# A change to a kernel

A Trainium2 kernel in raw Bass. Each change is traced through the code before it is run; then its result is given, and at the end why.

## The inputs

From the reference program:

~~~python
D_MODEL = 1024
BATCH = 1
SEQ = 256
DEPTH = 2
N_EVEN = (DEPTH + 1) // 2
N_ODD = DEPTH // 2
SB_HEADS = 8
SB_HEAD_DIM = 64
SB_WIDTH = SB_HEADS * SB_HEAD_DIM
Q_BLOCK = 128
CONV_WIDTH = D_MODEL // 2
CONV_KERNEL = 31
EVEN_IN = 3 * SB_WIDTH + 2 * CONV_WIDTH
EVEN_MIX = SB_WIDTH + CONV_WIDTH
POOL_WINDOWS = (2, 4, 8, 16)
POOL_GROUP = D_MODEL // len(POOL_WINDOWS)
N_EXPERTS = 64
TOP_K = 8
N_GROUPS = 8
TOPK_GROUPS = 4
EXPERT_FF = 256
SHARED_FF = 256
ROUTED_SCALE = 2.5
MOE_BLOCK = 256
EPS = 1e-6
kernel_name = "hybrid_sb_conformer_pool_moe_adaln"
_drawn_inputs = setup_inputs
def setup_inputs(seed: int = 0) -> dict:
    key = jax.random.key(seed)
    ks = jax.random.split(key, 26)
    f32 = jnp.float32
    D = D_MODEL
    nrm = lambda k, shape, fan: jax.random.normal(k, shape, f32) * (fan ** -0.5)
    rnd = lambda k, shape, s: s * jax.random.normal(k, shape, f32)
    return {
        "x": jax.random.normal(ks[0], (BATCH, SEQ, D), f32),
        "c": jax.random.normal(ks[1], (BATCH, D), f32),
        "ada_w": rnd(ks[2], (DEPTH, D, 6 * D), 0.01),
        "ada_b": rnd(ks[3], (DEPTH, 6 * D), 0.02),
        "norm1_g": 1.0 + rnd(ks[4], (DEPTH, D), 0.05),
        "norm2_g": 1.0 + rnd(ks[5], (DEPTH, D), 0.05),
        "ev_w_in": nrm(ks[6], (N_EVEN, D, EVEN_IN), D),
        "ev_dw_w": nrm(ks[7], (N_EVEN, CONV_KERNEL, 1, CONV_WIDTH), CONV_KERNEL),
        "ev_dw_b": rnd(ks[8], (N_EVEN, CONV_WIDTH), 0.02),
        "ev_ln_g": 1.0 + rnd(ks[9], (N_EVEN, CONV_WIDTH), 0.05),
        "ev_ln_b": rnd(ks[10], (N_EVEN, CONV_WIDTH), 0.02),
        "ev_w_out": nrm(ks[11], (N_EVEN, EVEN_MIX, D), EVEN_MIX),
        "od_w_in": nrm(ks[12], (N_ODD, D, D), D),
        "od_w_grp": nrm(ks[13], (N_ODD, len(POOL_WINDOWS), POOL_GROUP, POOL_GROUP), POOL_GROUP),
        "od_scale": 1.0 + rnd(ks[14], (N_ODD, D), 0.1),
        "od_w_out": nrm(ks[15], (N_ODD, D, D), D),
        "moe_w_router": nrm(ks[16], (DEPTH, D, N_EXPERTS), D),
        "moe_bias": rnd(ks[17], (DEPTH, N_EXPERTS), 0.01),
        "moe_w1": nrm(ks[18], (DEPTH, N_EXPERTS, D, EXPERT_FF), D),
        "moe_w3": nrm(ks[19], (DEPTH, N_EXPERTS, D, EXPERT_FF), D),
        "moe_w2": nrm(ks[20], (DEPTH, N_EXPERTS, EXPERT_FF, D), EXPERT_FF),
        "sh_w1": nrm(ks[21], (DEPTH, D, SHARED_FF), D),
        "sh_w3": nrm(ks[22], (DEPTH, D, SHARED_FF), D),
        "sh_w2": nrm(ks[23], (DEPTH, SHARED_FF, D), SHARED_FF),
        "final_g": 1.0 + rnd(ks[24], (D,), 0.05),
    }
def setup_inputs(seed=0):
    import zlib
    import numpy as np
    out = dict(_drawn_inputs(seed))
    spreads = {}
    factors = {'norm1_g': 2.785, 'ev_dw_b': 5.718, 'ev_ln_g': 4.267, 'ev_ln_b': 19.397}
    for name, (base, spread) in spreads.items():
        noise = np.random.default_rng([zlib.crc32(name.encode()), seed]).standard_normal(out[name].shape)
        drawn = base * np.exp(spread * noise) if base else spread * noise
        out[name] = __import__('jax').numpy.asarray(drawn.astype(out[name].dtype))
    for name, factor in factors.items():
        out[name] = (out[name] * factor).astype(out[name].dtype)
    return out
~~~

## The kernel

This version passes the check below. Parts that the changes do not touch are left out, as marked.

~~~python
from contextlib import ExitStack
import concourse.bass as bass
from concourse import mybir
F32 = mybir.dt.float32
F32R = mybir.dt.float32r
I32 = mybir.dt.int32
ALU = mybir.AluOpType
ACT = mybir.ActivationFunctionType
AX_X = mybir.AxisListType.X
P = 128
D = 1024
T = 256
TC = T // P
KD = D // P
HEADS, DH = 8, 64
SBW = HEADS * DH
CW = D // 2
TAPS = 31
PADC = TAPS - 1
MC = CW // P
WINDOWS = (2, 4, 8, 16)
PADP = 16
E = 64
GROUPS, PER = 8, 8
TOPG = 4
FF = 256
ROUTED_SCALE = 2.5
EPS = 1e-6
BIG = 1e30
BLK = 64
NBLK = T // BLK
PAIRS = E // 2
ADA = 6 * D
UNIT = 2048
NSLOT = 12
UC = UNIT // KD
ADAC = ADA // PAIRS
HB = 256
TW = P + 4
LOG0 = 23
LIST = 64
GW = 2 * P
V_C, V_G1, V_G2, V_OS, V_DW, V_DB, V_LG, V_LB, V_N = 0, 8, 24, 40, 48, 172, 176, 180, 184
class Chain:
    def __init__(self, eng, sem):
        self.eng, self.sem, self.n = eng, sem, 0
    def step(self, ins):
        ins.then_inc(self.sem, 1)
        self.n += 1
        return self.n
    def wait(self, upto=None):
        self.eng.wait_ge(self.sem, self.n if upto is None else upto)
def trunk(nc, x_d, vec_d, ada_w, ada_b, ev_w_in, ev_w_out, od_w_in, od_w_grp, od_w_out,
          w_router, moe_bias, w1, w3, w2, s1, s3, s2, final_g, out_d):
    with ExitStack() as ctx:
        def sb(name, shape, dt=F32, where=ctx):
            return where.enter_context(nc.sbuf_tensor(name, shape, dt))
        def sem(name):
            return ctx.enter_context(nc.semaphore(name))
        PS = ctx.enter_context(nc.psum_tensor("PS", [P, 8, 512], F32))
        ring = sb("ring", [P, NSLOT, UNIT])
# ... lines 62 to 70 left out
        scl = sb("scl", [P, 2, KD])
        shf = sb("shf", [P, 2, KD])
# ... lines 73 to 76 left out
        before = sb("before", [P, P])
        ones = sb("ones", [P, P])
        slotno = sb("slotno", [P, E])
        idcol = sb("idcol", [P, 2, 4])
# ... lines 81 to 97 left out
        up = sb("up", [P, KD, PADP + T], where=mixer)
# ... lines 99 to 103 left out
        xh = sb("xh", [P, TC, KD, P], F32R)
        xl = sb("xl", [P, TC, KD, P], F32R)
# ... lines 106 to 109 left out
        xg = [xn[:].rearrange("p b (k s) -> p (b k) s", s=GW), xg1[:]]
        hot = sb("hot", [P, 2, TC, GW], F32R)
        idw = sb("idw", [P, 2, TC, TW], F32R)
        hotT = sb("hotT", [P, TC, TW], F32R)
        wslot = sb("wslot", [P, 1])
        hid = sb("hid", [P, FF])
        hidT = sb("hidT", [P, 2, P])
        yh = sb("yh", [P, D], F32R)
        yl = sb("yl", [P, D], F32R)
# ... lines 119 to 125 left out
        wsp = sb("wsp", [P, TC, 2, E], F32R)
# ... lines 127 to 134 left out
        where = sb("where", [P, TC, 1 + NBLK * E])
        need = sb("need", [P, 8])
        rank = sb("rank", [P, 4])
        pick = sb("pick", [P, 3, LIST])
        ctlf = sb("ctlf", [P, 2 * LIST + 1])
        ctl = sb("ctl", [P, 2 * LIST + 1], I32)
# ... lines 141 to 204 left out
        list_filled = sem("list_filled")
# ... lines 206 to 226 left out
                self.slotw_ready = sem(f"{tag}_slotw_ready")
                self.scattered = sem(f"{tag}_scattered")
        main = [Flow(f"main{l}") for l in range(2)]
        more = [Flow(f"more{l}") for l in range(2)]
        more_up_free = [sem(f"more{l}_up_free") for l in range(2)]
        more_down_free = [sem(f"more{l}_down_free") for l in range(2)]
        more_landed = [[sem(f"more{l}_landed{s}") for s in range(3)] for l in range(2)]
        PIECES = ([("gate", m) for m in range(4)] + [("val", m) for m in range(4)]
                  + [("v", i) for i in range(4)] + [("k", m) for m in range(4)] + [("q", m) for m in range(4)])
        NACT_EVEN = 16
        ADA_FOLDS = [0, 2, 4, 6] + list(range(8, 16))
        ADA_ROWS = [1, 3, 5, 7] + list(range(16, 24))
# ... lines 239 to 246 left out
        occupant = [None] * NSLOT
# ... lines 248 to 262 left out
        for l, units in enumerate((even_units, odd_units)):
# ... lines 264 to 274 left out
            rows.append(before_experts)
            for s in range(NSLOT):
                uses[s] += PAIRS // 2
                occupant[s] = "more" if s < 3 else (main[l].down_filled, PAIRS - 1 if s < 6 else PAIRS)
        def unit_source(unit):
            kind, l, i = unit
            if kind == "ada":
                return ada_w[l].rearrange("(p k) n -> p k n", k=KD)[:, :, i * UC:(i + 1) * UC]
            if kind == "in":
                w = ev_w_in if l == 0 else od_w_in
                return w.rearrange("(p k) n -> p k n", k=KD)[:, :, i * UC:(i + 1) * UC]
            if kind == "out":
                w = ev_w_out if l == 0 else od_w_out
                return w.rearrange("(i r p) n -> i p r n", r=2, p=P)[i]
            if kind == "grp":
                return od_w_grp.rearrange("g (r p) n -> p (g r) n", p=P)
            return (s1, s3, s2)[i][l].rearrange("(p k) n -> p (k n)", p=P)
        def slot_view(s, rows):
            return ring[:, s, :].rearrange("p (k n) -> p k n", k=rows)
        def piece_bank(i):
            return PS[:, (0, 1, 5, 6)[i % 4], 0:T]
        block = ctx.enter_context(nc.Block())
        @block.sync
        def _(sp):
            sp.dma_start(x[:], x_d.rearrange("(c p) d -> p c d", p=P)).then_inc(x_landed, 16)
            last_trips = []
            def wait_occupant(who):
                if who == "more":
                    sp.wait_ge(more[0].down_filled, last_trips[0])
                elif who is not None:
                    sp.wait_ge(*who)
            PAIR_ORDER = ((0, 0), (0, 1), (1, 0), (1, 1), (0, 2), (1, 2))
            def load_pair(l, par, it=None, prev=None):
                f = main[l]
                for hf, i in PAIR_ORDER:
                    s = 6 * par + 3 * hf + i
                    if it is None:
                        wait_occupant(prev[s])
                        e = 2 * par + hf
                    else:
                        e = it * 4 + (2 * par + hf)
                        sp.wait_ge(f.up_filled if i < 2 else f.down_filled, it * 2 + (par - 1))
                    sp.dma_start(ring[:, s, :],
                                 (w1, w3, w2)[i][l, bass.ds(e, 1)].rearrange("o (p k) n -> p (o k n)", p=P)
                                 ).then_inc(landed[s], 16)
            def load_ada_next(pair, par, first):
                if not first:
                    sp.wait_ge(adab_used, pair - 1)
                sp.dma_start(adab[par].rearrange("p (k n) -> p k n", k=KD),
                             ada_w[1].rearrange("(p k) n -> p k n", k=KD)[:, :, bass.ds(pair * ADAC, ADAC)]
                             ).then_inc(adab_landed[par], 16)
            for l in range(2):
# ... lines 327 to 350 left out
                        load_pair(l, par, it)
                        if l == 0:
                            load_ada_next(it * 2 + par, par, False)
                f = main[l]
                sp.wait_ge(ctl_ready, l + 1)
                trips = sp.value_load(ctl[0:1, 0:1], min_val=1, max_val=LIST)
                last_trips.append(trips)
                with sp.Fori(0, trips) as i:
                    e = sp.value_load(ctl[0:1, bass.ds(i + (1 + LIST), 1)], min_val=0, max_val=E - 1)
                    for n, w in enumerate((w1, w3, w2)):
                        if n != 1:
                            sp.wait_ge((more_up_free if n == 0 else more_down_free)[l], i + 1)
                        sp.dma_start(ring[:, n, :], w[l, bass.ds(e, 1)].rearrange("o (p k) n -> p (o k n)", p=P)
                                     ).then_inc(more_landed[l][n], 16)
            sp.wait_ge(stored, 16 * TC)
        @block.gpsimd
        def _(pool):
            made = [0]
            def const(ins):
                ins.then_inc(pool_const, 1)
                made[0] += 1
                pool.wait_ge(pool_const, made[0])
            def put(dst, cmp, base, pattern, mult, fill=0.0):
                const(nc.gpsimd.affine_select(out=dst, in_=dst, compare_op=cmp, fill=fill, base=base,
                                              pattern=pattern, channel_multiplier=mult))
# ... lines 376 to 411 left out
        def _(act):
            SMALL = 4
# ... lines 414 to 421 left out
            def square_sums(n):
                if n == 0:
                    act.wait_ge(x_landed, 16)
                for c in range(TC):
                    ins = nc.scalar.activation(xn[:, c, :], x[:, c, :], ACT.Square, scale=float(D) ** -0.5,
                                               accum_out=stat[:, c:c + 1])
                    own.step(ins)
                own.wait()
                nc.scalar.activation(stat[:, 2:4], stat[:, 0:2], ACT.Sqrt, bias=eps[:, 0:1]).then_inc(rms_ready, 1)
            def modulate(n):
                if n == 0:
                    act.wait_ge(params_ready, 1)
                else:
                    act.wait_ge(params_ready, n + 1)
                for k in range(KD):
                    act.wait_ge(xT_filled, KD * n + 2 * (k // 2) + 2)
                    nc.scalar.activation(hT[:, k, :], PS[:, k // 2, (k % 2) * HB:(k % 2) * HB + HB], ACT.Identity,
                                         scale=scl[:, n % 2, k:k + 1], bias=shf[:, n % 2, k:k + 1]
                                         ).then_inc(hT_ready, 1)
            def copy_gates(l):
                for g in range(2):
                    act.wait_ge(gate_filled, 2 * l + g + 1)
                    nc.scalar.copy(gates[:, g, :].rearrange("p (b n) -> p b n", b=2), PS[:, 5:7, :]
                                   ).then_inc(gate_ready, 1)
# ... lines 446 to 490 left out
            def gather_out(f, filled, gp, part):
                act.wait_ge(f.gather_filled, filled)
                for k in range(2 * part, 2 * part + 2):
                    ins = nc.scalar.activation(xg[gp][:, k, :], PS[:, 7, (k % 2) * GW:(k % 2 + 1) * GW],
                                               ACT.Identity, scale=scl[:, 1, k:k + 1], bias=shf[:, 1, k:k + 1])
                ins.then_inc(f.gather_taken, 1)
            def silu(f, pr, rows=P):
                act.wait_ge(f.up_filled, pr + (f.base + 1))
                nc.scalar.activation(hid[0:rows, :], PS[0:rows, 6, 0:FF], ACT.Silu).then_inc(f.silu_ready, 1)
            def turn_out(f, pr):
                act.wait_ge(f.turn_filled, pr + (f.base + 1))
                nc.scalar.copy(hotT[:], PS[:, 7, :].rearrange("p (c n) -> p c n", c=TC)[:, :, 0:TW]
                               ).then_inc(f.turn_taken, 1)
            def y_high(f, pr, rows=P):
                act.wait_ge(f.down_filled, pr + (f.base + 1))
                act.wait_ge(f.slotw_ready, pr + (f.base + 1))
                nc.scalar.activation(yh[0:rows, :].rearrange("p (b n) -> p b n", b=2), PS[0:rows, 4:6, :], ACT.Copy,
                                     scale=wslot[0:rows, 0:1]).then_inc(f.y_high, 1)
            def moe(l):
                square_sums(2 * l + 1)
                modulate(2 * l + 1)
                act.wait_ge(logits_filled, l + 1)
                nc.scalar.activation(sc[:], PS[:, 6, 0:TC * E].rearrange("p (c e) -> p c e", c=TC), ACT.Sigmoid
                                     ).then_inc(scores_ready, 1)
                act.wait_ge(shared_filled, l + 1)
                nc.scalar.activation(shs, PS[:, 4, :], ACT.Silu).then_inc(shared_silu, 1)
                f = main[l]
                for part in range(4):
                    gather_out(f, part + 1, 0, part)
                def pair(pr, n, more_to_come=True):
                    silu(f, pr)
                    if more_to_come:
                        for h in range(2):
                            gather_out(f, pr * 2 + (5 + h), 1 - n // 2, 2 * (n % 2) + h)
                    turn_out(f, pr)
                    y_high(f, pr)
                with act.Fori(0, PAIRS // 4 - 1) as it:
                    for n in range(4):
                        pair(it * 4 + n, n)
                for n in range(4):
                    pair(PAIRS - 4 + n, n, n < 2)
                g = more[l]
                act.wait_ge(ctl_ready, l + 1)
                trips = act.value_load(ctl[0:1, 0:1], min_val=1, max_val=LIST)
                with act.Fori(0, trips) as i:
                    act.wait_ge(g.gather_filled, i + 1)
                    for k in range(KD):
                        ins = nc.scalar.activation(xg[0][:, k, 0:BLK], PS[:, 7, k * BLK:(k + 1) * BLK], ACT.Identity,
                                                   scale=scl[:, 1, k:k + 1], bias=shf[:, 1, k:k + 1])
                    ins.then_inc(g.gather_taken, 1)
                    silu(g, i, BLK)
                    turn_out(g, i)
                    y_high(g, i, BLK)
            copy_gates(0)
            act.wait_ge(xn_ready, 2)
            moe(0)
# ... lines 547 to 567 left out
        def _(dve):
            own = Chain(dve, dve_step)
            V = nc.vector
# ... lines 571 to 616 left out
            def residual(l, which):
                dve.wait_ge(gate_ready, 2 * l + which + 1)
                for c in range(TC):
                    for h in range(2):
                        b = 2 * c + h
                        if which == 0:
                            dve.wait_ge(out_filled, 4 * l + b + 1)
                        cols = slice(h * 512, (h + 1) * 512)
                        own.step(V.tensor_tensor(xn[:, c, cols], PS[:, b, :], gates[:, which, cols], ALU.mult))
                for c in range(TC):
                    for h in range(2):
                        cols = slice(h * 512, (h + 1) * 512)
                        own.wait(own.n if (c, h) == (1, 1) else own.n - 3 + 2 * c + h)
                        ins = V.tensor_tensor(x[:, c, cols], x[:, c, cols], xn[:, c, cols], ALU.add)
                ins.then_inc(xn_ready, 1)
# ... lines 632 to 700 left out
            def block_list(l):
# ... lines 702 to 718 left out
                    ins = V.tensor_scalar(pick[0:E, b, :], slotno[0:E, :], rank[0:E, b:b + 1], None, ALU.is_equal)
                ins.then_inc(pick_ready, 1)
                dve.wait_ge(list_filled, l + 1)
                own.step(V.tensor_reduce(ctlf[0:1, 0:1], PS[0:1, 4, 256:259], AX_X, ALU.add))
                own.wait()
                own.step(V.tensor_scalar(ctl[0:1, 0:1], ctlf[0:1, 0:1], 1.0, None, ALU.max))
                V.tensor_copy(ctl[0:1, 1:1 + 2 * LIST], PS[0:1, 4, 8:8 + 2 * LIST]).then_inc(ctl_ready, 1)
            def one_hot(pr, n):
                for c in range(TC):
                    for hf in range(2):
                        o = (n % 2) * P + hf * BLK
                        ins = V.tensor_scalar(hot[:, n // 2, c, o:o + BLK], slotno[:],
                                              where[:, c, bass.ds(pr * 2 + (1 + hf), 1)], None, ALU.is_equal)
                return ins
# ... lines 733 to 735 left out
                                        wsp[:, c, :, bass.ds(pr * 2, 2)].bitcast(F32))
                return ins
            def one_hot_more(f, i):
                code = dve.value_load(ctl[0:1, bass.ds(i + 1, 1)], min_val=0, max_val=NBLK * E)
                e = dve.value_load(ctl[0:1, bass.ds(i + (1 + LIST), 1)], min_val=0, max_val=E - 1)
                for c in range(TC):
                    V.tensor_scalar(hot[:, 0, c, 0:BLK], slotno[:], where[:, c, bass.ds(code, 1)], None, ALU.is_equal)
                for c in range(TC):
                    ins = V.tensor_copy(idw[:, 0, c, P:TW].rearrange("p (s e) -> p s e", s=2)[:, :, 0:1],
                                        wsp[:, c, :, bass.ds(e, 1)].bitcast(F32))
                ins.then_inc(f.hot_ready, 1)
            def hidden(f, pr, rows=P):
                dve.wait_ge(f.silu_ready, pr + (f.base + 1))
                V.tensor_tensor(hid[0:rows, :], PS[0:rows, 6, FF:2 * FF], hid[0:rows, :], ALU.mult
                                ).then_inc(f.hidden_ready, 1)
                dve.wait_ge(f.hidT_filled, pr + (f.base + 1))
                V.tensor_copy(hidT[:, :, 0:rows], PS[:, 6, 0:2 * P].rearrange("p (m s) -> p m s", m=2)[:, :, 0:rows]
                              ).then_inc(f.hidT_taken, 1)
            def slot_weights(f, pr, halves=2):
                dve.wait_ge(f.turn_taken, pr + (f.base + 1))
                for hf in range(halves):
                    rows = slice(hf * BLK, (hf + 1) * BLK)
                    parts = hotT[rows, :, P + hf:TW:2].bitcast(F32)
                    ins = V.tensor_reduce(wslot[rows, :], parts, mybir.AxisListType.XY, ALU.add)
                ins.then_inc(f.slotw_ready, 1)
            def y_low(f, pr, rows=P):
                dve.wait_ge(f.y_high, pr + (f.base + 1))
                V.scalar_tensor_tensor(out=yl[0:rows, :].rearrange("p (b n) -> p b n", b=2), in0=PS[0:rows, 4:6, :],
                                       scalar=wslot[0:rows, 0:1],
                                       in1=yh[0:rows, :].bitcast(F32).rearrange("p (b n) -> p b n", b=2),
                                       op0=ALU.mult, op1=ALU.subtract).then_inc(f.y_split, 1)
            def fold_ada_next(pr, par):
                dve.wait_ge(adab_landed[par], (pr - par) * 8 + 16)
                wv = adab[par].rearrange("p (k n) -> p k n", k=KD)
                cols = acc[:, bass.ds(pr * ADAC, ADAC)]
                for k in range(KD):
                    if k:
                        dve.wait_ge(ada_step, pr * (KD - 1) + k)
                    ins = V.scalar_tensor_tensor(out=cols if k == KD - 1 else adat[:], in0=wv[:, k, :],
                                                 scalar=cond[:, k:k + 1], in1=cols if k == 0 else adat[:],
                                                 op0=ALU.mult, op1=ALU.add)
                    ins.then_inc(ada_step if k < KD - 1 else adab_used, 1)
            def moe(l):
                f = main[l]
                scale_x(2 * l + 1)
                route(l)
                for n in range(2):
                    slot_weight_columns(n, n)
                    one_hot(n, n).then_inc(f.hot_ready, 1)
                dve.wait_ge(shared_silu, l + 1)
                V.tensor_tensor(shid.rearrange("p m t -> p (m t)"), PS[:, 5, :], shs, ALU.mult
                                ).then_inc(shared_hidden, 1)
                for n in range(2, 4):
                    one_hot(n, n).then_inc(f.hot_ready, 1)
                block_list(l)
                def pair(pr, n, pairs_left=4):
                    hidden(f, pr)
                    if l == 0:
                        fold_ada_next(pr, n % 2)
                    slot_weights(f, pr)
                    if pairs_left > 1:
                        dve.wait_ge(f.turn_filled, pr + 1)
                        ins = slot_weight_columns(pr + 2, n % 2)
                        if pairs_left > 3:
                            ins = one_hot(pr + 4, n)
                        ins.then_inc(f.hot_ready, 1)
                    y_low(f, pr)
                if l == 0:
                    dve.wait_ge(bias_landed[1], 16)
                with dve.Fori(0, PAIRS // 4 - 1) as it:
                    for n in range(4):
                        pair(it * 4 + n, n)
                for n in range(4):
                    pair(PAIRS - 4 + n, n, 3 - n)
                g = more[l]
                trips = dve.value_load(ctl[0:1, 0:1], min_val=1, max_val=LIST)
                dve.wait_ge(f.turn_filled, PAIRS + f.base)
                own.step(V.memset(hot[:, 0, :, BLK:P].bitcast(F32), 0.0))
                own.wait()
                with dve.Fori(0, trips) as i:
                    one_hot_more(g, i)
                    hidden(g, i, BLK)
                    slot_weights(g, i, 1)
                    y_low(g, i, BLK)
                dve.wait_ge(g.scattered, trips)
                residual(l, 1)
            dve.wait_ge(cond_ready, 1)
            dve.wait_ge(bias_landed[0], 16)
# ... lines 824 to 934 left out
        def _(pe):
            M = nc.tensor.matmul
            def transposes(n):
                pe.wait_ge(xn_ready, 2 * n + 1)
                if n == 0:
                    pe.wait_ge(consts, 1)
                for k in range(KD):
                    for c in range(TC):
                        o = (k % 2) * HB + c * P
                        ins = nc.tensor.transpose(PS[:, k // 2, o:o + P], xn[:, c, k::KD], ident[:])
                    ins.then_inc(xT_filled, 1)
# ... lines 946 to 960 left out
            def landed_wait(unit):
                s, n = at[unit]
                pe.wait_ge(landed[s], n)
                return s
# ... lines 965 to 994 left out
            def gather(f, gp, part):
                for k in range(2 * part, 2 * part + 2):
                    o, n = (k % 2) * GW, 0
                    for c in range(TC):
                        for half in (xh, xl):
                            ins = M(PS[:, 7, o:o + GW], half[:, c, k, :], hot[:, gp, c, :],
                                    start=(n == 0), stop=(n == 3))
                            n += 1
                ins.then_inc(f.gather_filled, 1)
            def up(f, gp, first_slot, experts, freed=()):
                for slots in experts:
                    for _, sm, val in slots[0:2]:
                        pe.wait_ge(sm, val)
                for k in range(KD):
                    for hf, slots in enumerate(experts):
                        rows = slice(hf * BLK, (hf + 1) * BLK)
                        tokens = slice(first_slot + hf * BLK, first_slot + (hf + 1) * BLK)
                        s = slots[0][0]
                        w13 = ring[:, s:s + 2, :].rearrange("p j (k n) -> p j k n", k=KD)
                        ins = M(PS[rows, 6, :], xg[gp][:, k, tokens], w13[:, :, k, :], start=(k == 0), stop=(k == KD - 1))
                        if k == 0 and hf < len(freed):
                            ins.then_inc(freed[hf], 1)
                ins.then_inc(f.up_filled, 1)
            def turn_hidden(f, hidden_at):
                pe.wait_ge(f.hidden_ready, hidden_at)
                for m in range(2):
                    ins = nc.tensor.transpose(PS[:, 6, m * P:(m + 1) * P], hid[:, m::2], ident[:])
                ins.then_inc(f.hidT_filled, 1)
            def turn(f, n, gather_at, freed=None):
                pe.wait_ge(f.gather_taken, gather_at)
                o = (n % 2) * P
                for c in range(TC):
                    ins = M(PS[:, 7, c * HB:c * HB + TW], hot[:, n // 2, c, o:o + P], idw[:, n % 2, c, :],
                            start=True, stop=True)
                    if freed is not None and c == 0:
                        ins.then_inc(freed, 1)
                ins.then_inc(f.turn_filled, 1)
            def down(f, experts, hidden_at):
                pe.wait_ge(f.hidT_taken, hidden_at)
                for slots in experts:
                    pe.wait_ge(slots[2][1], slots[2][2])
                for h in range(2):
                    for j in range(2):
                        for hf, slots in enumerate(experts):
                            rows = slice(hf * BLK, (hf + 1) * BLK)
                            ins = M(PS[rows, 4 + h, :], hidT[:, j, rows],
                                    slot_view(slots[2][0], 2)[:, j, h * 512:(h + 1) * 512],
                                    start=(j == 0), stop=(j == 1))
                ins.then_inc(f.down_filled, 1)
            def scatter(f, split_at, rows=P, freed=None):
                pe.wait_ge(f.y_split, split_at)
                for c in range(TC):
                    for h in range(2):
                        for part in (yh, yl):
                            ins = M(PS[:, 2 * c + h, :], hotT[0:rows, c, 0:P], part[0:rows, h * 512:(h + 1) * 512],
                                    start=False, stop=False, skip_group_check=True)
                            if freed is not None:
                                ins.then_inc(freed, 1)
                                freed = None
                ins.then_inc(f.scattered, 1)
            def moe(l):
                n = 2 * l + 1
                transposes(n)
# ... lines 1058 to 1089 left out
                B = f.base
# ... lines 1091 to 1107 left out
                M(PS[0:E, 4, 0:3], before[0:E, 0:E], need[0:E, 0:3], start=True, stop=False)
                M(PS[0:E, 4, 0:3], ones[0:E, 0:E], need[0:E, 3:6], start=False, stop=True).then_inc(rank_filled, 1)
                pe.wait_ge(pick_ready, l + 1)
                for t in range(2):
                    for b in range(3):
                        M(PS[0:1, 4, 8 + t * LIST:8 + (t + 1) * LIST], idcol[0:E, 1 - t, b:b + 1], pick[0:E, b, :],
                          start=(b == 0), stop=(b == 2))
                M(PS[0:1, 4, 256:259], ones[0:E, 0:1], need[0:E, 0:3], start=True, stop=True).then_inc(list_filled, 1)
                def pair(pr, n, gathers=True, first=False, last=False):
                    par, gp = n % 2, n // 2
                    def slot(hf, i):
                        s = 6 * par + 3 * hf + i
                        return s, landed[s], (pr - par) * 8 + (16 * expert_uses[l][s] + 16)
                    experts = [[slot(hf, i) for i in range(3)] for hf in range(2)]
                    if par == 0:
                        pe.wait_ge(f.gather_taken, pr * 2 + 4)
                    up(f, gp, par * P, experts, (more_up_free[l], more_down_free[l]) if last else ())
                    if not first:
                        pe.wait_ge(f.turn_taken, pr)
                    if gathers:
                        if par == 0:
                            pe.wait_ge(f.hot_ready, pr + 4)
                        gather(f, 1 - gp, 2 * par)
                    if not first:
                        scatter(f, pr)
                    turn_hidden(f, pr + 1)
                    if gathers:
                        pe.wait_ge(f.gather_taken, pr * 2 + 5)
                        gather(f, 1 - gp, 2 * par + 1)
                    if first:
                        pe.wait_ge(ctl_ready, l + 1)
                    down(f, experts, pr + 1)
                    if not gathers:
                        pe.wait_ge(f.hot_ready, pr + 3)
                    turn(f, n, pr * 2 + 6 if gathers else 2 * PAIRS)
                for n in range(4):
                    pair(n, n, first=n == 0)
                with pe.Fori(1, PAIRS // 4 - 1) as it:
                    for n in range(4):
                        pair(it * 4 + n, n)
                for n in range(4):
                    pair(PAIRS - 4 + n, n, gathers=n < 2, last=n == 3)
                scatter(f, B + PAIRS)
                g = more[l]
                trips = pe.value_load(ctl[0:1, 0:1], min_val=1, max_val=LIST)
                pe.wait_ge(f.turn_taken, B + PAIRS)
                with pe.Fori(0, trips) as i:
                    def slot(n):
                        return n, more_landed[l][n], i * 16 + 16
                    pe.wait_ge(g.hot_ready, i + 1)
                    for k in range(KD):
                        n = 0
                        for c in range(TC):
                            for part in (xh, xl):
                                ins = M(PS[:, 7, k * BLK:(k + 1) * BLK], part[:, c, k, :], hot[:, 0, c, 0:BLK],
                                        start=(n == 0), stop=(n == 3))
                                n += 1
                    ins.then_inc(g.gather_filled, 1)
                    pe.wait_ge(g.gather_taken, i + 1)
                    experts = [[slot(n) for n in range(3)]]
                    up(g, 0, 0, experts)
                    turn(g, 0, i + 1, more_up_free[l])
                    turn_hidden(g, i + 1)
                    down(g, experts, i + 1)
                    scatter(g, i + 1, BLK, more_down_free[l])
            def ada_rows(units, bank):
                for h, i in enumerate(units):
                    s = landed_wait(("ada", 0, i))
                    wv = slot_view(s, KD)
                    for k in range(KD):
                        ins = M(PS[0:1, bank, h * HB:h * HB + UC], cond[:, k:k + 1], wv[:, k, :],
                                start=(k == 0), stop=(k == KD - 1))
                    ins.then_inc(ada_row_filled, 1)
# ... lines 1181 to 1249 left out
            def even_ready(kk):
                if kk >= 4:
                    pe.wait_ge(conv_mix, kk - 3)
# ... lines 1253 to 1257 left out
            def odd_taken(i):
                pe.wait_ge(proj_taken, NACT_EVEN + i + 1)
# ... lines 1260 to 1278 left out
_NAMES = ["x", "vec", "ada_w", "ada_b", "ev_w_in", "ev_w_out", "od_w_in", "od_w_grp", "od_w_out",
          "moe_w_router", "moe_bias", "moe_w1", "moe_w3", "moe_w2", "sh_w1", "sh_w3", "sh_w2", "final_g"]
def kernel(**inputs):
# ... lines 1282 to 1298 left out
    for name in _NAMES:
        arrays[f"in_{name}"] = np.ascontiguousarray(a[name])
        args.append(nc.dram_tensor(f"in_{name}", a[name].shape, mybir.dt.from_np(a[name].dtype),
                                   kind="ExternalInput").ap())
    args.append(nc.dram_tensor("out", (T, D), F32, kind="ExternalOutput").ap())
# ... lines 1304 to 1307 left out
~~~

## The check

Each version is built for the chip and then run in the instruction-level simulator with its race detector on. The run must end, and the outputs must be finite and agree with the reference within bounds. A version can fail by a data race, a semaphore race, a deadlock, NaN or inf, wrong values, a read of memory that it has not written, or a refusal by the build. The simulator fills memory that was never written with NaN and refuses most reads of bytes that still belong to an earlier tile.

## Change 1, to the kernel above

~~~diff
--- before.py
+++ after.py
@@ -227,10 +227,9 @@
                 self.slotw_ready = sem(f"{tag}_slotw_ready")
                 self.scattered = sem(f"{tag}_scattered")
         main = [Flow(f"main{l}") for l in range(2)]
-        more = [Flow(f"more{l}") for l in range(2)]
         more_up_free = [sem(f"more{l}_up_free") for l in range(2)]
         more_down_free = [sem(f"more{l}_down_free") for l in range(2)]
-        more_landed = [[sem(f"more{l}_landed{s}") for s in range(3)] for l in range(2)]
+        more_landed = [[sem(f"more{l}_landed{s}") for s in range(6)] for l in range(2)]
         PIECES = ([("gate", m) for m in range(4)] + [("val", m) for m in range(4)]
                   + [("v", i) for i in range(4)] + [("k", m) for m in range(4)] + [("q", m) for m in range(4)])
         NACT_EVEN = 16
@@ -275,7 +274,7 @@
             rows.append(before_experts)
             for s in range(NSLOT):
                 uses[s] += PAIRS // 2
-                occupant[s] = "more" if s < 3 else (main[l].down_filled, PAIRS - 1 if s < 6 else PAIRS)
+                occupant[s] = "more" if s < 6 else (main[l].down_filled, PAIRS)
         def unit_source(unit):
             kind, l, i = unit
             if kind == "ada":
@@ -300,7 +299,7 @@
             last_trips = []
             def wait_occupant(who):
                 if who == "more":
-                    sp.wait_ge(more[0].down_filled, last_trips[0])
+                    sp.wait_ge(main[0].down_filled, last_trips[0] + PAIRS)
                 elif who is not None:
                     sp.wait_ge(*who)
             PAIR_ORDER = ((0, 0), (0, 1), (1, 0), (1, 1), (0, 2), (1, 2))
@@ -351,17 +350,18 @@
                         load_pair(l, par, it)
                         if l == 0:
                             load_ada_next(it * 2 + par, par, False)
-                f = main[l]
                 sp.wait_ge(ctl_ready, l + 1)
-                trips = sp.value_load(ctl[0:1, 0:1], min_val=1, max_val=LIST)
+                trips = sp.value_load(ctl[0:1, 0:1], min_val=1, max_val=LIST // 4)
                 last_trips.append(trips)
                 with sp.Fori(0, trips) as i:
-                    e = sp.value_load(ctl[0:1, bass.ds(i + (1 + LIST), 1)], min_val=0, max_val=E - 1)
-                    for n, w in enumerate((w1, w3, w2)):
-                        if n != 1:
-                            sp.wait_ge((more_up_free if n == 0 else more_down_free)[l], i + 1)
-                        sp.dma_start(ring[:, n, :], w[l, bass.ds(e, 1)].rearrange("o (p k) n -> p (o k n)", p=P)
-                                     ).then_inc(more_landed[l][n], 16)
+                    both = [sp.value_load(ctl[0:1, bass.ds(i * 2 + (1 + LIST + hf), 1)], min_val=0, max_val=E - 1)
+                            for hf in range(2)]
+                    for hf, n in PAIR_ORDER:
+                        s = 3 * hf + n
+                        sp.wait_ge((more_down_free if n == 2 else more_up_free)[l], i + 1)
+                        sp.dma_start(ring[:, s, :],
+                                     (w1, w3, w2)[n][l, bass.ds(both[hf], 1)].rearrange("o (p k) n -> p (o k n)", p=P)
+                                     ).then_inc(more_landed[l][s], 16)
             sp.wait_ge(stored, 16 * TC)
         @block.gpsimd
         def _(pool):
@@ -494,18 +494,24 @@
                     ins = nc.scalar.activation(xg[gp][:, k, :], PS[:, 7, (k % 2) * GW:(k % 2 + 1) * GW],
                                                ACT.Identity, scale=scl[:, 1, k:k + 1], bias=shf[:, 1, k:k + 1])
                 ins.then_inc(f.gather_taken, 1)
-            def silu(f, pr, rows=P):
+            def more_gather_out(f, filled, j):
+                act.wait_ge(f.gather_filled, filled)
+                for k in range(4 * j, 4 * j + 4):
+                    ins = nc.scalar.activation(xg[0][:, k, 0:P], PS[:, 7, (k % 4) * P:(k % 4 + 1) * P],
+                                               ACT.Identity, scale=scl[:, 1, k:k + 1], bias=shf[:, 1, k:k + 1])
+                ins.then_inc(f.gather_taken, 1)
+            def silu(f, pr):
                 act.wait_ge(f.up_filled, pr + (f.base + 1))
-                nc.scalar.activation(hid[0:rows, :], PS[0:rows, 6, 0:FF], ACT.Silu).then_inc(f.silu_ready, 1)
+                nc.scalar.activation(hid[:], PS[:, 6, 0:FF], ACT.Silu).then_inc(f.silu_ready, 1)
             def turn_out(f, pr):
                 act.wait_ge(f.turn_filled, pr + (f.base + 1))
                 nc.scalar.copy(hotT[:], PS[:, 7, :].rearrange("p (c n) -> p c n", c=TC)[:, :, 0:TW]
                                ).then_inc(f.turn_taken, 1)
-            def y_high(f, pr, rows=P):
+            def y_high(f, pr):
                 act.wait_ge(f.down_filled, pr + (f.base + 1))
                 act.wait_ge(f.slotw_ready, pr + (f.base + 1))
-                nc.scalar.activation(yh[0:rows, :].rearrange("p (b n) -> p b n", b=2), PS[0:rows, 4:6, :], ACT.Copy,
-                                     scale=wslot[0:rows, 0:1]).then_inc(f.y_high, 1)
+                nc.scalar.activation(yh[:].rearrange("p (b n) -> p b n", b=2), PS[:, 4:6, :], ACT.Copy,
+                                     scale=wslot[:, 0:1]).then_inc(f.y_high, 1)
             def moe(l):
                 square_sums(2 * l + 1)
                 modulate(2 * l + 1)
@@ -517,30 +523,28 @@
                 f = main[l]
                 for part in range(4):
                     gather_out(f, part + 1, 0, part)
-                def pair(pr, n, more_to_come=True):
+                def pair(pr, n, to_come=4):
                     silu(f, pr)
-                    if more_to_come:
-                        for h in range(2):
+                    for h in range(2):
+                        if to_come > 2:
                             gather_out(f, pr * 2 + (5 + h), 1 - n // 2, 2 * (n % 2) + h)
+                        elif to_come == 1:
+                            more_gather_out(f, 2 * PAIRS + 1 + h, h)
                     turn_out(f, pr)
                     y_high(f, pr)
                 with act.Fori(0, PAIRS // 4 - 1) as it:
                     for n in range(4):
                         pair(it * 4 + n, n)
                 for n in range(4):
-                    pair(PAIRS - 4 + n, n, n < 2)
-                g = more[l]
+                    pair(PAIRS - 4 + n, n, 4 - n)
                 act.wait_ge(ctl_ready, l + 1)
-                trips = act.value_load(ctl[0:1, 0:1], min_val=1, max_val=LIST)
+                trips = act.value_load(ctl[0:1, 0:1], min_val=1, max_val=LIST // 4)
                 with act.Fori(0, trips) as i:
-                    act.wait_ge(g.gather_filled, i + 1)
-                    for k in range(KD):
-                        ins = nc.scalar.activation(xg[0][:, k, 0:BLK], PS[:, 7, k * BLK:(k + 1) * BLK], ACT.Identity,
-                                                   scale=scl[:, 1, k:k + 1], bias=shf[:, 1, k:k + 1])
-                    ins.then_inc(g.gather_taken, 1)
-                    silu(g, i, BLK)
-                    turn_out(g, i)
-                    y_high(g, i, BLK)
+                    silu(f, i + PAIRS)
+                    turn_out(f, i + PAIRS)
+                    y_high(f, i + PAIRS)
+                    for j in range(2):
+                        more_gather_out(f, i * 2 + (2 * PAIRS + 3 + j), j)
             copy_gates(0)
             act.wait_ge(xn_ready, 2)
             moe(0)
@@ -719,7 +723,9 @@
                     ins = V.tensor_scalar(pick[0:E, b, :], slotno[0:E, :], rank[0:E, b:b + 1], None, ALU.is_equal)
                 ins.then_inc(pick_ready, 1)
                 dve.wait_ge(list_filled, l + 1)
-                own.step(V.tensor_reduce(ctlf[0:1, 0:1], PS[0:1, 4, 256:259], AX_X, ALU.add))
+                own.step(V.tensor_scalar(ctlf[0:1, 1:1 + LIST // 2], PS[0:1, 4, 8:8 + LIST:2], 0.5, None, ALU.is_gt))
+                own.wait()
+                own.step(V.tensor_reduce(ctlf[0:1, 0:1], ctlf[0:1, 1:1 + LIST // 2], AX_X, ALU.add))
                 own.wait()
                 own.step(V.tensor_scalar(ctl[0:1, 0:1], ctlf[0:1, 0:1], 1.0, None, ALU.max))
                 V.tensor_copy(ctl[0:1, 1:1 + 2 * LIST], PS[0:1, 4, 8:8 + 2 * LIST]).then_inc(ctl_ready, 1)
@@ -736,33 +742,32 @@
                                         wsp[:, c, :, bass.ds(pr * 2, 2)].bitcast(F32))
                 return ins
             def one_hot_more(f, i):
-                code = dve.value_load(ctl[0:1, bass.ds(i + 1, 1)], min_val=0, max_val=NBLK * E)
-                e = dve.value_load(ctl[0:1, bass.ds(i + (1 + LIST), 1)], min_val=0, max_val=E - 1)
-                for c in range(TC):
-                    V.tensor_scalar(hot[:, 0, c, 0:BLK], slotno[:], where[:, c, bass.ds(code, 1)], None, ALU.is_equal)
-                for c in range(TC):
-                    ins = V.tensor_copy(idw[:, 0, c, P:TW].rearrange("p (s e) -> p s e", s=2)[:, :, 0:1],
-                                        wsp[:, c, :, bass.ds(e, 1)].bitcast(F32))
+                for hf in range(2):
+                    code = dve.value_load(ctl[0:1, bass.ds(i * 2 + (1 + hf), 1)], min_val=0, max_val=NBLK * E)
+                    e = dve.value_load(ctl[0:1, bass.ds(i * 2 + (1 + LIST + hf), 1)], min_val=0, max_val=E - 1)
+                    for c in range(TC):
+                        V.tensor_scalar(hot[:, 0, c, hf * BLK:(hf + 1) * BLK], slotno[:],
+                                        where[:, c, bass.ds(code, 1)], None, ALU.is_equal)
+                    for c in range(TC):
+                        ins = V.tensor_copy(idw[:, 0, c, P:TW].rearrange("p (s e) -> p s e", s=2)[:, :, hf:hf + 1],
+                                            wsp[:, c, :, bass.ds(e, 1)].bitcast(F32))
                 ins.then_inc(f.hot_ready, 1)
-            def hidden(f, pr, rows=P):
+            def hidden(f, pr):
                 dve.wait_ge(f.silu_ready, pr + (f.base + 1))
-                V.tensor_tensor(hid[0:rows, :], PS[0:rows, 6, FF:2 * FF], hid[0:rows, :], ALU.mult
-                                ).then_inc(f.hidden_ready, 1)
+                V.tensor_tensor(hid[:], PS[:, 6, FF:2 * FF], hid[:], ALU.mult).then_inc(f.hidden_ready, 1)
                 dve.wait_ge(f.hidT_filled, pr + (f.base + 1))
-                V.tensor_copy(hidT[:, :, 0:rows], PS[:, 6, 0:2 * P].rearrange("p (m s) -> p m s", m=2)[:, :, 0:rows]
-                              ).then_inc(f.hidT_taken, 1)
-            def slot_weights(f, pr, halves=2):
+                V.tensor_copy(hidT[:], PS[:, 6, 0:2 * P].rearrange("p (m s) -> p m s", m=2)).then_inc(f.hidT_taken, 1)
+            def slot_weights(f, pr):
                 dve.wait_ge(f.turn_taken, pr + (f.base + 1))
-                for hf in range(halves):
+                for hf in range(2):
                     rows = slice(hf * BLK, (hf + 1) * BLK)
                     parts = hotT[rows, :, P + hf:TW:2].bitcast(F32)
                     ins = V.tensor_reduce(wslot[rows, :], parts, mybir.AxisListType.XY, ALU.add)
                 ins.then_inc(f.slotw_ready, 1)
-            def y_low(f, pr, rows=P):
+            def y_low(f, pr):
                 dve.wait_ge(f.y_high, pr + (f.base + 1))
-                V.scalar_tensor_tensor(out=yl[0:rows, :].rearrange("p (b n) -> p b n", b=2), in0=PS[0:rows, 4:6, :],
-                                       scalar=wslot[0:rows, 0:1],
-                                       in1=yh[0:rows, :].bitcast(F32).rearrange("p (b n) -> p b n", b=2),
+                V.scalar_tensor_tensor(out=yl[:].rearrange("p (b n) -> p b n", b=2), in0=PS[:, 4:6, :],
+                                       scalar=wslot[:, 0:1], in1=yh[:].bitcast(F32).rearrange("p (b n) -> p b n", b=2),
                                        op0=ALU.mult, op1=ALU.subtract).then_inc(f.y_split, 1)
             def fold_ada_next(pr, par):
                 dve.wait_ge(adab_landed[par], (pr - par) * 8 + 16)
@@ -799,6 +804,9 @@
                         if pairs_left > 3:
                             ins = one_hot(pr + 4, n)
                         ins.then_inc(f.hot_ready, 1)
+                    elif pairs_left == 1:
+                        dve.wait_ge(f.turn_filled, pr + 1)
+                        one_hot_more(f, 0)
                     y_low(f, pr)
                 if l == 0:
                     dve.wait_ge(bias_landed[1], 16)
@@ -807,17 +815,15 @@
                         pair(it * 4 + n, n)
                 for n in range(4):
                     pair(PAIRS - 4 + n, n, 3 - n)
-                g = more[l]
-                trips = dve.value_load(ctl[0:1, 0:1], min_val=1, max_val=LIST)
-                dve.wait_ge(f.turn_filled, PAIRS + f.base)
-                own.step(V.memset(hot[:, 0, :, BLK:P].bitcast(F32), 0.0))
-                own.wait()
+                trips = dve.value_load(ctl[0:1, 0:1], min_val=1, max_val=LIST // 4)
                 with dve.Fori(0, trips) as i:
-                    one_hot_more(g, i)
-                    hidden(g, i, BLK)
-                    slot_weights(g, i, 1)
-                    y_low(g, i, BLK)
-                dve.wait_ge(g.scattered, trips)
+                    hidden(f, i + PAIRS)
+                    slot_weights(f, i + PAIRS)
+                    dve.wait_ge(f.turn_filled, i + (PAIRS + 1))
+                    one_hot_more(f, i + 1)
+                    y_low(f, i + PAIRS)
+                dve.wait_ge(f.scattered, trips + PAIRS)
+                dve.wait_ge(f.gather_taken, trips * 2 + (2 * PAIRS + 2))
                 residual(l, 1)
             dve.wait_ge(cond_ready, 1)
             dve.wait_ge(bias_landed[0], 16)
@@ -1041,17 +1047,26 @@
                                     slot_view(slots[2][0], 2)[:, j, h * 512:(h + 1) * 512],
                                     start=(j == 0), stop=(j == 1))
                 ins.then_inc(f.down_filled, 1)
-            def scatter(f, split_at, rows=P, freed=None):
+            def scatter(f, split_at):
                 pe.wait_ge(f.y_split, split_at)
                 for c in range(TC):
                     for h in range(2):
                         for part in (yh, yl):
-                            ins = M(PS[:, 2 * c + h, :], hotT[0:rows, c, 0:P], part[0:rows, h * 512:(h + 1) * 512],
+                            ins = M(PS[:, 2 * c + h, :], hotT[:, c, 0:P], part[:, h * 512:(h + 1) * 512],
                                     start=False, stop=False, skip_group_check=True)
+                ins.then_inc(f.scattered, 1)
+            def more_gather(f, j, freed=None):
+                for k in range(4 * j, 4 * j + 4):
+                    o, n = (k % 4) * P, 0
+                    for c in range(TC):
+                        for part in (xh, xl):
+                            ins = M(PS[:, 7, o:o + P], part[:, c, k, :], hot[:, 0, c, 0:P],
+                                    start=(n == 0), stop=(n == 3))
                             if freed is not None:
                                 ins.then_inc(freed, 1)
                                 freed = None
-                ins.then_inc(f.scattered, 1)
+                            n += 1
+                ins.then_inc(f.gather_filled, 1)
             def moe(l):
                 n = 2 * l + 1
                 transposes(n)
@@ -1110,9 +1125,9 @@
                 pe.wait_ge(pick_ready, l + 1)
                 for t in range(2):
                     for b in range(3):
-                        M(PS[0:1, 4, 8 + t * LIST:8 + (t + 1) * LIST], idcol[0:E, 1 - t, b:b + 1], pick[0:E, b, :],
-                          start=(b == 0), stop=(b == 2))
-                M(PS[0:1, 4, 256:259], ones[0:E, 0:1], need[0:E, 0:3], start=True, stop=True).then_inc(list_filled, 1)
+                        ins = M(PS[0:1, 4, 8 + t * LIST:8 + (t + 1) * LIST], idcol[0:E, 1 - t, b:b + 1], pick[0:E, b, :],
+                                start=(b == 0), stop=(b == 2))
+                ins.then_inc(list_filled, 1)
                 def pair(pr, n, gathers=True, first=False, last=False):
                     par, gp = n % 2, n // 2
                     def slot(hf, i):
@@ -1128,18 +1143,24 @@
                         if par == 0:
                             pe.wait_ge(f.hot_ready, pr + 4)
                         gather(f, 1 - gp, 2 * par)
+                    if last:
+                        pe.wait_ge(f.hot_ready, PAIRS + 3)
+                        more_gather(f, 0)
                     if not first:
                         scatter(f, pr)
                     turn_hidden(f, pr + 1)
                     if gathers:
                         pe.wait_ge(f.gather_taken, pr * 2 + 5)
                         gather(f, 1 - gp, 2 * par + 1)
+                    if last:
+                        pe.wait_ge(f.gather_taken, 2 * PAIRS + 1)
+                        more_gather(f, 1)
                     if first:
                         pe.wait_ge(ctl_ready, l + 1)
                     down(f, experts, pr + 1)
                     if not gathers:
                         pe.wait_ge(f.hot_ready, pr + 3)
-                    turn(f, n, pr * 2 + 6 if gathers else 2 * PAIRS)
+                    turn(f, n, 2 * PAIRS + 2 if last else pr * 2 + 6 if gathers else 2 * PAIRS)
                 for n in range(4):
                     pair(n, n, first=n == 0)
                 with pe.Fori(1, PAIRS // 4 - 1) as it:
@@ -1147,29 +1168,23 @@
                         pair(it * 4 + n, n)
                 for n in range(4):
                     pair(PAIRS - 4 + n, n, gathers=n < 2, last=n == 3)
-                scatter(f, B + PAIRS)
-                g = more[l]
-                trips = pe.value_load(ctl[0:1, 0:1], min_val=1, max_val=LIST)
-                pe.wait_ge(f.turn_taken, B + PAIRS)
+                trips = pe.value_load(ctl[0:1, 0:1], min_val=1, max_val=LIST // 4)
                 with pe.Fori(0, trips) as i:
-                    def slot(n):
-                        return n, more_landed[l][n], i * 16 + 16
-                    pe.wait_ge(g.hot_ready, i + 1)
-                    for k in range(KD):
-                        n = 0
-                        for c in range(TC):
-                            for part in (xh, xl):
-                                ins = M(PS[:, 7, k * BLK:(k + 1) * BLK], part[:, c, k, :], hot[:, 0, c, 0:BLK],
-                                        start=(n == 0), stop=(n == 3))
-                                n += 1
-                    ins.then_inc(g.gather_filled, 1)
-                    pe.wait_ge(g.gather_taken, i + 1)
-                    experts = [[slot(n) for n in range(3)]]
-                    up(g, 0, 0, experts)
-                    turn(g, 0, i + 1, more_up_free[l])
-                    turn_hidden(g, i + 1)
-                    down(g, experts, i + 1)
-                    scatter(g, i + 1, BLK, more_down_free[l])
+                    experts = [[(3 * hf + n, more_landed[l][3 * hf + n], i * 16 + 16) for n in range(3)]
+                               for hf in range(2)]
+                    pe.wait_ge(f.gather_taken, i * 2 + (2 * PAIRS + 2))
+                    up(f, 0, 0, experts)
+                    scatter(f, i + PAIRS)
+                    turn(f, 0, i * 2 + (2 * PAIRS + 2), more_up_free[l])
+                    turn_hidden(f, i + (PAIRS + 1))
+                    down(f, experts, i + (PAIRS + 1))
+                    pe.wait_ge(f.hot_ready, i + (PAIRS + 4))
+                    pe.wait_ge(f.turn_taken, i + (PAIRS + 1))
+                    more_gather(f, 0, more_down_free[l])
+                    pe.wait_ge(f.gather_taken, i * 2 + (2 * PAIRS + 3))
+                    more_gather(f, 1)
+                scatter(f, trips + PAIRS)
+                pe.wait_ge(f.gather_taken, trips * 2 + (2 * PAIRS + 2))
             def ada_rows(units, bank):
                 for h, i in enumerate(units):
                     s = landed_wait(("ada", 0, i))
~~~

### Trace

**Step 1. The hunks, in order.**
- Setup: the `more` Flows go; `more_landed` grows from 3 to 6 semaphores per layer.
- `occupant`: slots 0-5 become "more", slots 6-11 `(main[l].down_filled, PAIRS)`.
- `wait_occupant`: waits `main[0].down_filled` for `last_trips[0] + PAIRS`.
- SP loop: two experts per trip into slots 0-5, trips at most 16.
- ACT: `more_gather_out` (bank 7, `xg[0]`, columns 0:128); full-row silu and y_high; `to_come`; the tail counts on `main`.
- DVE `block_list`: trips counted from even code positions, through `ctlf[1:33]`.
- DVE: `one_hot_more` fills both halves; full-row helpers; prefetch at `pairs_left == 1`; new loop and end waits.
- PE: `scatter` simplified, `more_gather` added, `list_filled` moved, last-pair gathers, new tail loop.

**Step 2. The trip count.** Codes lie in bank 4 at 8:72. `tensor_scalar` reads `8:8+LIST:2`, 32 fp32 values, into `ctlf[0:1, 1:33]`, inside the 129 columns; `own.wait()` precedes the reduce, and another precedes the max. A list of 5 fills positions 0..4, so 0, 2, 4 count: 3 trips, the ceiling of 5/2. A real code must exceed 0.5: `where` has `1 + NBLK*E` columns and column `1+e` is block 0, so overflow codes are at least 65. Rank construction is partly left out, but the old total-trips loop already needed a compact list. Does 16 suffice? 256 tokens times 8 give 2048 assignments; an overflow block costs at least 64 further tokens beyond one, so at most 31 blocks and 16 trips. `max_val=LIST // 4` holds.

**Step 3. `list_filled`.** `ins` is the matmul t=1, b=2, the last write to 8:136. The Trainium skill (TensorE) says matmuls complete in program order, so all six are in. PE's next write to bank 4 is `down` of pair 0, behind `ctl_ready`. Columns 256:259 have no printed reader left.

**Step 4. Reading past the list.** On the final trip `one_hot_more(f, i + 1)` has i+1 = 16 at most: code index 34, expert index 98, inside 129. Unfilled positions sum zeros, giving code 0 and expert 0, within `min_val=0`. This reads `where[:, c, 0]`. Its writer is left out; the old loop, forced to one trip, would read the same column for an empty list. With a column that matches no slot, the padding half has zero hot rows, so zero weight. Nothing printed contradicts that.

**Step 5. hot_ready.** Initial 4; the 28 looped pairs bring 32; n=0 and n=1 (`pairs_left` 3, 2) bring 34; n=2 (`pairs_left` 1) calls `one_hot_more(f, 0)`, giving 35. PE in pair 31 waits `PAIRS + 3` = 35. Pairs 30 and 31 wait 33 and 34 before `turn`, matching the columns made in pairs 28 and 29. Trip i adds 36+i, and PE waits `i + (PAIRS + 4)`. The counts agree.

**Step 6. Is the prefetch early?** It overwrites `hot[:, 0, :, 0:128]` and `idw[:, 0]`. DVE waits `turn_filled` for 31. Turn 30 reads `hot[:, 1]` and `idw[:, 0]`, and it is finished; turn 29 was the last reader of `hot[:, 0]`; turn 31 reads `hot[:, 1]` and `idw[:, 1]`. No overlap. `ctl` is older still: PE passed `ctl_ready` before the first `down`, so `turn_filled` carries that order to the DVE value loads. Expressions with i=0 are plain integers.

**Step 7. Gather counts and bank 7 in pair 31.** Four initial parts plus 30 pairs of two make 64. `to_come` is 4, 3, 2, 1; ACT gathers at 4 and 3, skips at 2, and at 1 waits 65 and 66. PE makes these with `more_gather(f, 0)` and `(f, 1)`. Before the first, PE waited `turn_taken` 31, so turn 30's contents are out. Before the second it waits `gather_taken` 65. Turn 31 waits 66. Each half writes four 128-column regions, exactly 512 fp32. Every accumulation group finishes before the next `start`, so clearing the bank's bits loses nothing.

`xg[0]` was last read by `up` 29; ACT's silu of pair 31 waits `up_filled` 32, so that read is finished.

**Step 8. Does pair 31 deadlock?** PE: up 31, hot 35, more_gather 0, scatter waiting `y_split` 31. DVE gives 35 before `y_low(30)`, which needs `y_high` 31; ACT gives it before silu 31, from down 30 and slot weights 30. DVE then does hidden 31, PE transposes, ACT takes 65, PE issues more_gather 1, then down and turn. No cycle.

**Step 9. First trip, i=0.** PE waits `gather_taken` 66 and slots 0,1,3,4 at 16. `up` writes bank 6, last emptied by `hidT_taken` 32, which down 31 awaited. `scatter` waits `y_split` 32. Is hotT ready without a direct `turn_taken` wait? DVE waited `turn_taken` 32 in `slot_weights` before `y_low`, so the wait covers it. The same edge covers turn 31 leaving bank 7 and reads of banks 4 and 5. `turn` then gives 33, `turn_hidden` waits 33, `down` waits 33 and uses slots 2 and 5. Then hot 36, turn_taken 33, more_gather gives 67; ACT waits `0 + 67`, takes it, PE waits 67 and gives 68.

ACT's order is silu 33, turn_out 33, y_high 33, gathers 67 and 68. DVE's is hidden, slot weights, turn_filled 33, one_hot_more, y_low. PE needs hot 36 before 67; DVE gives it after turn_taken 33, needing nothing from y_high. It advances.

**Step 10. Middle trip i=7 and last.** PE waits gather 80, y_split 39, turn_filled becomes 40, hot 43, turn_taken 40, gathers 81 and 82. ACT waits 81 and 82. ACT's `xg[0]` writes follow `down_filled` 40, so follow this trip's `up`. With trips=3, the last trip ends at gather 72, and both end waits ask `3*2 + 66` = 72. Scattered: 31 in pairs, 3 in trips, 1 final = 35 = trips + PAIRS. DVE's wait also orders the surplus ACT write of `xn` (aliased by `xg[0]`) before `residual` rewrites it.

**Step 11. Ring slots.** In `up` 31 the first k=0 matmuls raise both free semaphores; down 30 completed before, so slots 0-5 are free while 31 uses 6-11. Trip i raises up_free to i+2 at `turn`, after `up`, and down_free to i+2 at `more_gather`, after `down`. SP waits i+1 in each trip. Every slot has its own semaphore, waited at `i*16+16`, so no two in-flight DMAs share a count. The skill's DMA page demands the full 16, which is waited. Later layer loads wait down_filled trips+32, the last down; slots 6-11 wait 32. The `landed` counts are untouched.

**Step 12. Halves and operands.** `idw` columns P+hf and P+2+hf hold high and low weights; `slot_weights` reads `P + hf:TW:2`. They match. hot 0:128 is fully written, replacing the memset; hid, hidT, wslot, yh and yl rows are all written. `hid` is rewritten by silu 33 only after up_filled 33, behind transpose 31. PSUM writes in the changed code remain TensorE's. Semaphore use drops overall, since two Flows go and six semaphores come. Flow's `base` is left out; pair waits such as `pr + 1` next to `pr + (f.base + 1)` fit only base 0 for `main`.

**Step 13. Weighing.** No fault was found. The riskiest access is ACT's write of `xg[0]`, over `xn`, prefetched once too often; `dve.wait_ge(f.gather_taken, trips * 2 + (2 * PAIRS + 2))` closes it. The residue is column 0 of `where` and unseen users of `more`. The forecast is a pass.

Verdict before the run: it passes the check (chance of passing: 88 in 100).

### Result

The version passed the check. It also gave the right result on a Trainium2 chip.

## Why change 1 passed

A near version failed with a data race:

~~~text
RaceCondition: Single-core race (core 0)
WRITE(hot) without proper synchronization with prior op READ(hot) which is PE instruction #2219, but this WRITE is only synchronized with PE instructions through #2205.
Prior Instruction I-4922 :  PE Matmult out=[dt.float32@PS_set+3712:[[4096, 128], [1, 128]]] in=[dt.float32r@hot_set:[[1024, 128], [1, 128]], dt.float32r@xl_set+128:[[2048, 128], [1, 128]]] start_tensor_calc=False stop_tensor_calc=False tile_size=(128, 128) tile_position=(0, 0) 
[cut]
~~~

From that version to this one:

~~~diff
--- before.py
+++ after.py
@@ -824,4 +824,5 @@
                     y_low(f, i + PAIRS)
                 dve.wait_ge(f.scattered, trips + PAIRS)
+                dve.wait_ge(f.gather_taken, trips * 2 + (2 * PAIRS + 2))
                 residual(l, 1)
             dve.wait_ge(cond_ready, 1)
@@ -1178,5 +1179,5 @@
                     turn_hidden(f, i + (PAIRS + 1))
                     down(f, experts, i + (PAIRS + 1))
-                    pe.wait_ge(f.hot_ready, i + (PAIRS + 2))
+                    pe.wait_ge(f.hot_ready, i + (PAIRS + 4))
                     pe.wait_ge(f.turn_taken, i + (PAIRS + 1))
                     more_gather(f, 0, more_down_free[l])
@@ -1184,4 +1185,5 @@
                     more_gather(f, 1)
                 scatter(f, trips + PAIRS)
+                pe.wait_ge(f.gather_taken, trips * 2 + (2 * PAIRS + 2))
             def ada_rows(units, bank):
                 for h, i in enumerate(units):
~~~

The tail prefetches `hot`, so each trip's `more_gather` must wait for that trip's own refill. Before the tail, DVE has raised `hot_ready` to 4 + 28 + 2 + 1 = 35. The last 1 is `one_hot_more(f, 0)`. In trip i, `one_hot_more(f, i + 1)` raises it to 36 + i, and PE waits `i + (PAIRS + 4)` = i + 36.

The near version waited `i + (PAIRS + 2)` = i + 34, which was met before trip i's refill. That refill follows DVE's waits for `hidT_filled`, `turn_taken` and `turn_filled` at i + 33, and PE's part in all three is done in `turn` and `turn_hidden`, before its gather. Nothing then ordered the gather's reads of `hot` against DVE's writes.

The message names such a read: PS offset 3712 = 7·512 + 128, with `xl_set+128` and the first `hot` row. That is `more_gather(f, 0)` with k = 1, c = 0. The write's own text is cut. The code leaves the same trip's `one_hot_more`, because the next one waits for a later turn. The numbers fit: the read is the sixth matmul of the gather and `down` has eight, so 14 back from #2219 is #2205, the last transpose of `turn_hidden`, if waits are not numbered.

The rule comes from code and message: a wait must name a count that shows the awaited write finished, not one met before it. The two added `gather_taken` waits cover ACT's surplus last take, which reads bank 7 and writes `xn`. No shown run tests them alone.

The trace in hindsight. Step 5 decided it: it counted 35 before the tail, 36 + i in trip i, and matched PE's wait. Step 9 placed the refill between `turn` and the gather. Step 13 ranked the surplus write of `xg[0]` as riskiest; the near run shows the refill of `hot` breaking, which step 5 had closed. The code settles the counts of steps 7 to 11 on recount. Steps 2, 4 and 12 rested partly on left-out lines: the compact list, column 0 of `where`, and `base`. The pass makes those readings likely for the tested inputs.

To carry over. When a loop prefetches the next trip's operand into the buffer it gathers from, count the producer's increments through the prologue and check that trip i waits for trip i's own refill, not an earlier count.
